# A change to a kernel

A Trainium2 kernel in Tile. Each change is traced through the code before it is run; then its result is given, and at the end why.

## The inputs

From the reference program:

~~~python
D_MODEL = 2048
BATCH = 1
SEQ = 256
DEPTH = 1
GDN_HEADS = 8
GDN_HEAD_DIM = 128
GDN_WIDTH = GDN_HEADS * GDN_HEAD_DIM
GDN_CONV = 4
GDN_CHUNK = 64
MOBA_HEADS = 8
MOBA_HEAD_DIM = 128
MOBA_WIDTH = MOBA_HEADS * MOBA_HEAD_DIM
MOBA_BLOCK = 256
MOBA_TOPK = 3
MOBA_QBLOCK = 64
ROPE_THETA = 500000.0
ROPE_DIM = MOBA_HEAD_DIM // 4
D_FF = 5632
FFN_CONV = 3
NORM_EPS = 1e-6
NEG_INF = -1e30
IN_SPLITS = (3 * GDN_WIDTH, GDN_HEADS, GDN_HEADS, GDN_WIDTH, 3 * MOBA_WIDTH, D_MODEL, D_MODEL)
IN_DIM = sum(IN_SPLITS)
kernel_name = "hybrid_gdn_moba_convffn"
_drawn_inputs = setup_inputs
def setup_inputs(seed: int = 0) -> dict:
    key = jax.random.key(seed)
    ks = jax.random.split(key, 20)
    f32 = jnp.float32
    L = DEPTH
    def nrm(k, shape, scale):
        return jax.random.normal(k, shape, f32) * scale
    x = nrm(ks[0], (BATCH, SEQ, D_MODEL), 1.0)
    positions = jnp.broadcast_to(jnp.arange(SEQ, dtype=jnp.int32), (BATCH, SEQ))
    ln1 = 1.0 + nrm(ks[1], (L, D_MODEL), 0.02)
    w_in = nrm(ks[2], (L, D_MODEL, IN_DIM), D_MODEL ** -0.5)
    gdn_conv = nrm(ks[3], (L, GDN_CONV, 3 * GDN_WIDTH), GDN_CONV ** -0.5)
    gdn_a_log = jnp.log(jax.random.uniform(ks[4], (L, GDN_HEADS), f32, 1.0, 16.0))
    dt = jnp.exp(jax.random.uniform(ks[5], (L, GDN_HEADS), f32, math.log(1e-3), math.log(1e-1)))
    gdn_dt_bias = dt + jnp.log(-jnp.expm1(-dt))
    gdn_norm = 1.0 + nrm(ks[6], (L, GDN_HEAD_DIM), 0.02)
    w_branch_a = nrm(ks[7], (L, GDN_WIDTH, D_MODEL), GDN_WIDTH ** -0.5)
    w_branch_b = nrm(ks[8], (L, MOBA_WIDTH, D_MODEL), MOBA_WIDTH ** -0.5)
    w_out = nrm(ks[9], (L, D_MODEL, D_MODEL), D_MODEL ** -0.5)
    ln2 = 1.0 + nrm(ks[10], (L, D_MODEL), 0.02)
    w_up = nrm(ks[11], (L, D_MODEL, 2 * D_FF), D_MODEL ** -0.5)
    ffn_conv = nrm(ks[12], (L, FFN_CONV, 2 * D_FF), FFN_CONV ** -0.5)
    ffn_conv_bias = nrm(ks[13], (L, 2 * D_FF), 0.01)
    w_down = nrm(ks[14], (L, D_FF, D_MODEL), D_FF ** -0.5)
    final_norm = 1.0 + nrm(ks[15], (D_MODEL,), 0.02)
    return {"x": x, "positions": positions, "ln1": ln1, "w_in": w_in, "gdn_conv": gdn_conv,
            "gdn_a_log": gdn_a_log, "gdn_dt_bias": gdn_dt_bias, "gdn_norm": gdn_norm,
            "w_branch_a": w_branch_a, "w_branch_b": w_branch_b, "w_out": w_out, "ln2": ln2,
            "w_up": w_up, "ffn_conv": ffn_conv, "ffn_conv_bias": ffn_conv_bias,
            "w_down": w_down, "final_norm": final_norm}
def setup_inputs(seed=0):
    import zlib
    import numpy as np
    out = dict(_drawn_inputs(seed))
    spreads = {}
    factors = {'ln1': 4.473, 'gdn_norm': 8.0, 'ln2': 13.867, 'ffn_conv_bias': 27.179, 'final_norm': 7.54}
    for name, (base, spread) in spreads.items():
        noise = np.random.default_rng([zlib.crc32(name.encode()), seed]).standard_normal(out[name].shape)
        drawn = base * np.exp(spread * noise) if base else spread * noise
        out[name] = jnp.asarray(drawn.astype(out[name].dtype))
    for name, factor in factors.items():
        out[name] = (out[name] * factor).astype(out[name].dtype)
    return out
~~~

## The kernel

This version passes the check below. Parts that the changes do not touch are left out, as marked.

~~~python
import math
from contextlib import ExitStack, nullcontext
from fractions import Fraction
import numpy as np
import concourse.bass as bass
import concourse.tile as tile
from concourse import mybir
from concourse._compat import with_exitstack
F32 = mybir.dt.float32
F32R = mybir.dt.float32r
I32 = mybir.dt.int32
AF = mybir.ActivationFunctionType
ALU = mybir.AluOpType
AX = mybir.AxisListType
PSUM = bass.MemoryType.PSUM
P = 128
T = 256
D = 2048
KD = D // P
H = 8
KB = H
DFF = 5632
NF = DFF // P
EPS = 1e-6
# ... lines 25 to 35 stand in the diff
]
def const_array():
    c = {}
    i = np.arange(P)
    c["ident"] = np.eye(P)
    c["nm"] = np.where(i[None, :] >= i[:, None], 0.0, -1e30)
    c["mb"] = np.kron(np.eye(4), np.ones((32, 32)))
    rows = np.zeros((16, 8, 2, 80))
    for r in range(16):
        rows[:, r // 2, :, r % 2 * 32 + r] = 1.0
    c["rows"] = rows
# ... lines 47 to 52 left out
def pi_parts(scale, n):
    out = []
    two_pi = Fraction("6.283185307179586476925286766559005768394338798750211641949889")
    rest = two_pi * Fraction(scale)
    for i in range(n - 1):
        e = math.floor(math.log2(float(rest))) - 11
        q = Fraction(2) ** e
        part = (rest // q) * q
        out.append(float(part))
        rest -= part
    out.append(float(np.float32(float(rest))))
    return out
@with_exitstack
# ... lines 66 to 72 stand in the diff
        def __getattr__(self, op):
            f = getattr(self.eng, op)
            def run(*args, **kw):
                n = max([a.free_size() for a in (*args, *kw.values()) if hasattr(a, "free_size")], default=0)
# ... lines 77 to 89 stand in the diff
    wpool = wst.enter_context(tc.tile_pool(name="wpool", bufs=2))
    def r3(t, b):
        return t.rearrange("p (a b) -> p a b", b=b)
    def mmg(ps, pairs, start=True, stop=True, **kw):
# ... lines 94 to 114 stand in the diff
            step(jobs, jobs[0])
    spent, mark = [0], [None]
    stream, made, gone, due, passed = [], [], set(), [0], [0]
    def pump():
        while len(made) < min(due[0], 2 * len(stream)):
            n, h = divmod(len(made), 2)
            if n > 1 and (n - 2, h) not in gone:
                return
            t = stream[n]
            if h == 0 and "raw" not in t:
                t["raw"] = fetch(t["src"])
            with tc.issue_after(t["after"]) if "after" in t else nullcontext():
                made.append(load_half(t["raw"], h, **t["how"]))
    taken = [0]
    def take():
        n = taken[0]
        taken[0] += 1
        due[0] = 2 * n + 4
        passed[0] = 0
        pump()
        return n, made[2 * n:2 * n + 2]
    def main_mm(ps, a, b, start, stop):
        mark[0] = pe.matmul(ps, a, b, start=start, stop=stop, skip_group_check=True).ins
        passed[0] += b.free_size()
        if passed[0] >= 6144:
            due[0] = 2 * taken[0] + 3
# ... lines 141 to 147 left out
    def split(hi, lo, src):
        highs.append(act.copy(hi, src))
# ... lines 150 to 154 left out
    def halves(at, into=None):
        return into or [wpool.tile([P, HALF + 64], F32R, name=t, tag=t, bufs=4)[:, at:at + HALF] for t in ("wh", "wl")]
    def fetch(src):
        raw = wpool.tile([P, 2048], F32, name="wraw", tag="wraw", bufs=3)
        sp.dma_start(raw, src)
        return raw
    def load_w(src, into=(None, None), piece=HALF, raw=None, at=0):
        raw = raw or fetch(src)
        return [load_half(raw, h, piece, at, into[h]) for h in range(2)]
    def load_half(raw, h, piece=HALF, at=0, into=None):
        wh, wl = halves(at, into)
        for o in range(0, HALF, piece):
            lows.append(split(wh[:, o:o + piece], wl[:, o:o + piece], raw[:, h * HALF + o:h * HALF + o + piece]))
# ... lines 168 to 178 left out
    class Parts:
        def __init__(self, pool, kt, name, turned=0, **kw):
            self.kt = kt
            self.flat = pool.tile([P, kt * 2 * T + turned * (64 + len(TURNED) * T)], F32R, name=name, **kw)
# ... lines 183 to 190 left out
    def psum_pools(mm, sd):
        if pst[2]:
            pst[2].close()
        pst[2] = ExitStack()
        pst[0] = pst[2].enter_context(tc.tile_pool(name="ps_mm", bufs=mm, space=PSUM, reuse_waits="tile"))
        pst[1] = pst[2].enter_context(tc.tile_pool(name="ps_sd", bufs=sd, space=PSUM, reuse_waits="tile"))
# ... lines 197 to 201 left out
    def block(ps, j, nw, x, kt, k0=0, k1=None, turn=False):
        n, w = nw
        for k in range(k0, k1 or kt):
            o = (k + (j * kt if kt == H else 0)) * P
            wh, wl = cut(w, o, P)
            for w_, a in ((wh, 0), (wh, 1), (wl, 0)):
                main_mm(ps[:, j], w_, x.one(k, a, turn), j == k == a == 0 and w_ is wh,
                        k == kt - 1 and w_ is wl)
            if (o + P) % HALF == 0:
                gone.add((n, o // HALF))
    def chunk(x, kt, name, steps=((0, 0, None), (1, 0, None)), c=None):
        ps = mmt("ps_" + name)
        ws = {}
# ... lines 215 to 221 stand in the diff
        for j, k0, k1 in steps:
            if j not in ws:
                ws[j] = take()
            block(ps, j, ws[j], x, kt, k0, k1, bool(again) and name in ("gdn", "z", "moba"))
        return ps
    def join(dst, ps, r):
        with tc.high_priority():
            dve.tensor_tensor(dst, ps, r, op=ALU.mult)
    def scaled(xv, lnv, k, x, eng=None):
        for j in range(xv.shape[1]):
            if eng is dve:
# ... lines 233 to 247 left out
    hp = hst.enter_context(tc.tile_pool(name="hp", bufs=1, side="right"))
    hc = Parts(hp, KD, "hc", 1, tag="hc")
    gts = [keep.tile([P, 2, T], F32, name=f"gt{c}") for c in range(2)]
    front = ExitStack()
    fk = front.enter_context(tc.tile_pool(name="fk", bufs=1))
    n1 = ExitStack()
    g = n1.enter_context(tc.tile_pool(name="n1", bufs=1, side="right"))
# ... lines 255 to 257 left out
    xs, ws = xw[:, :, :T], xw[:, :, T:]
    steps = [(k, k + 1) for k in range(6)] + [(k, k + 2) for k in range(6, KD, 2)]
    for a, e in steps:
# ... lines 261 to 263 left out
        sp.dma_start(first[:, o[0]:o[1]], w_first[:, o[0]:o[1]])
    sp.dma_start(vc, vec)
# ... lines 266 to 271 left out
    for a, e in steps:
# ... lines 273 to 276 left out
        lows.append(split(*wv, ws[:, a:e]))
# ... lines 278 to 293 left out
    sp.dma_start(wbd, w_bd)
    bd = fk.tile([16, 2], F32, name="bd")
    sp.dma_start(bd, bdv)
    cwv = fk.tile([P, 24, 4], F32, name="cwv")
    sp.dma_start(cwv, convw)
    csize = sum(n for _, n in CONST_FIELDS)
    ct = fk.tile([P, csize], F32, name="ct")
    sp.dma_start(ct, cst)
# ... lines 302 to 314 left out
    again.append(True)
# ... lines 316 to 328 left out
    def tiles(srcs, **how):
        for t in srcs:
            stream.append({"src": t, "how": how})
    def values(gr):
        tiles([w_mv[2 * gr + q] for q in range(4)], at=PLACE["v"])
    for gr in range(4):
        for a in range(0 if gr else 2, 4):
            tiles(pair(w_gdn, 4 * gr + a), at=24)
        if gr == 3:
            values(2)
        for a in range(2):
            tiles(pair(w_moba, 2 * gr + a), at=24)
        if gr == 0:
            values(0)
    stream[0]["after"] = summed.ins
    stream[1]["after"] = turned_over.ins
    for c in range(16):
        tiles(pair(w_gate, c), at=24)
    for c in range(8):
        tiles([w_ba[c], w_bb[c]], at=24)
    for c in range(8):
        tiles(pair(w_o, c), at=24, piece=HALF if c else 512)
    for c in range(NF):
        tiles([w_up[c], w_up[NF + c]], at=24)
    z0 = fk.tile([16, T], F32, name="z0")
    beta = z0
    with tc.issue_after(rooted.ins):
        act.copy(z0, s[:16, :])
    ea = fk.tile([16, 1], F32, name="ea")
    gc = fk.tile([16, T], F32, name="gc")
    CS = fk.tile([P, 2, P], F32, name="CS")
    cols = fk.tile([P, 7, 16], F32, name="cols")
    n1.close()
# ... lines 362 to 378 stand in the diff
        dve.tensor_scalar(ang, ang, C["invf"], None, op0=ALU.mult)
        qn = m.tile([P, 32], F32, name="qn", tag="s_")
        MAGIC = 1.5 * 2 ** 23
        def turns(src, scale):
            with late():
                dve.tensor_scalar(qn, src, 1.0 / (2 * math.pi * scale), MAGIC, op0=ALU.mult, op1=ALU.add)
            dve.tensor_scalar(qn, qn, -MAGIC, None, op0=ALU.add)
        def less(dst, part):
            dve.scalar_tensor_tensor(dst, qn, -part, dst, op0=ALU.mult, op1=ALU.add)
        lo1 = m.tile([P, 32], F32, name="lo1", tag="pT_")
        lo2 = m.tile([P, 32], F32, name="lo2", tag="pT_")
# ... lines 390 to 412 left out
        less(ang, f1)
        less(ang, f2)
        less(ang, f3)
        dve.tensor_scalar(ang, ang, 3.1415925, -3.1415925, op0=ALU.min, op1=ALU.max)
        cs = m.tile([P, 2, 32], F32, name="cs_", tag="s_")
        act.activation(cs[:, 1], ang, AF.Sin)
        act.activation(cs[:, 0], ang, AF.Sin, scale=0.5)
        yield
        dve.tensor_tensor(cs[:, 0], cs[:, 0], cs[:, 0], op=ALU.mult)
        dve.tensor_scalar(cs[:, 0], cs[:, 0], -2.0, 1.0, op0=ALU.mult, op1=ALU.add)
# ... lines 423 to 429 stand in the diff
    def decay():
        nz, ez, den, sv, s2, pv, spv, gt = (m.tile([16, T], F32, name=n, tag=t) for n, t in (
            ("nz", "qk0"), ("ez", "qk0"), ("den", "qk1"), ("sv", "qk1"), ("s2", "s_"), ("pv", "s_"),
            ("spv", "pT_"), ("gt", "pT_")))
        for o in (32, 64, 96):
            dve.tensor_tensor(z0, z0, s[o:o + 16, :], op=ALU.add)
        yield
        dve.tensor_tensor(z0, z0, R1[:16, :], op=ALU.mult)
        zb = gc
        dve.tensor_scalar(zb, z0, bd[:, 0:1], None, op0=ALU.add)
# ... lines 440 to 456 left out
        yield
        dve.scalar_tensor_tensor(pv, pv, 1.0, sv, op0=ALU.add, op1=ALU.mult)
        dve.tensor_scalar(spv, zb, 0.0, None, op0=ALU.max)
        dve.scalar_tensor_tensor(spv, pv, 2.0, spv, op0=ALU.mult, op1=ALU.add)
        yield
        dve.tensor_scalar(gt, spv, ea, -1.0, op0=ALU.mult, op1=ALU.mult)
        for i in range(2):
            dve.tensor_tensor_scan(gc[:, i * P:(i + 1) * P], ones[:16, :], gt[:, i * P:(i + 1) * P], 0.0,
                                   op0=ALU.mult, op1=ALU.add)
        yield
# ... lines 467 to 472 stand in the diff
        pt = sdt("pt_cols")
        pt_.append(pt)
        for i in range(2):
            pe.transpose(pt[:, i * 16:i * 16 + 16], gc[:, i * P:(i + 1) * P], ident[:16, :16])
            pe.transpose(pt[:, 48 + i * 16:64 + i * 16], beta[:, i * P:(i + 1) * P], ident[:16, :16])
        pe.transpose(pt[:, 32:48], rem, ident[:16, :16])
        for i in range(2):
            pe.transpose(pt[:, 80 + 16 * i:96 + 16 * i], R1[:16, i * P:(i + 1) * P], ident[:16, :16])
    def turned_out():
# ... lines 482 to 488 stand in the diff
            un = g.tile([P, 2, T], F32, name="un", bufs=1)
            join(un, ps, R1b)
            return un
        if now:
            flushed(quick)
            un_ = begin()
        def turns():
            un = un_ if now else begin()
            joined.append(ps)
            yield
# ... lines 499 to 507 left out
            if to is None:
# ... lines 509 to 512 left out
    def soon(f):
# ... lines 514 to 516 left out
        quick.append(turns())
    dG = dr.tile([16, T], F32, name="dG", bufs=1)
    dS = dr.tile([2, 32, T], F32, name="dS", bufs=1)
    S1 = fk.tile([P, 2, P], F32, name="S1")
    S2 = fk.tile([P, 2, P], F32, name="S2")
    UB = fk.tile([P, 2, 2, P], F32, name="UB")
    for t in (S1, S2, UB):
        pool.memset(t, 0.0)
    def dram(t, offset, *ap):
        return bass.AP(tensor=t.tensor, offset=t.offset + offset, ap=[list(x) for x in ap])
    def wait(n):
        for _ in range(n):
            yield
    def late():
        return tc.issue_after(lows[-1].ins)
# ... lines 532 to 537 stand in the diff
        act.activation(sq, kq[:, 1], AF.Square)
        yield
        kqh = g.tile([P, 2, 2, T], F32R, name="kqh", bufs=1)
        kql = g.tile([P, 2, 2, T], F32R, name="kql", bufs=1)
        split(kqh, kql, kq)
        yield
        pq = sdt("ssq")[:, :P]
        for c, (i, j) in enumerate(((0, 0), (0, 1), (1, 0), (1, 1))):
            pe.matmul(pq[32 * c:32 * c + 32], ones[:, :32], sq[:, j, i * P:(i + 1) * P], start=True, stop=True,
                      skip_group_check=True)
        yield
        act.copy(sq[:, 0, :P], pq)
        p0 = []
        for j in range(2):
            p0.append(r3(sdt("g0"), T))
# ... lines 553 to 556 left out
        if left:
            turned_in(left[0])
        yield
        st = gl.tile([P, 8, 4], F32, name="st", bufs=3)
# ... lines 561 to 563 left out
        if left:
            turned_out()
            left.clear()
# ... lines 567 to 569 left out
                dve.scalar_tensor_tensor(jk, d[j], 1.0, ident, op0=ALU.mult, op1=ALU.mult,
                                         accum_out=st[:, 1, 2 * i + j:2 * i + j + 1])
        norms(0, [p0[j][:, 0, :P] for j in range(2)])
        yield
        norms(1, [p1[:, j, 0, :] for j in range(2)])
        dve.tensor_scalar(st[:, 0, :], pq[:, ::32], EPS, P * EPS, op0=ALU.add, op1=ALU.mult)
        dve.tensor_scalar(st[:, 3, :], st[:, 1, :], EPS, None, op0=ALU.add)
        dve.reciprocal(st[:, 3, :], st[:, 3, :])
        dve.tensor_tensor(st[:, 3, :].rearrange("p (a b) -> p a b", b=2),
                          st[:, 3, :].rearrange("p (a b) -> p a b", b=2), cols[:, 3:5, h0:h0 + 2], op=ALU.mult)
        for j in range(2):
# ... lines 581 to 587 stand in the diff
            gv = gam[:, j, 0:2, :].rearrange("p a b -> p (a b)")
            dve.scalar_tensor_tensor(aq0[:, j], p0[j], st[:, 3, j:j + 1], gv[:, None, :].to_broadcast([P, 2, T]),
                                     op0=ALU.mult, op1=ALU.mult)
        rt2 = gl.tile([P, 2, 2], F32, name="rt2")
        for j in range(2):
            for b in range(2):
                o = slice(64 * b, 64 * b + 64)
                act.activation(rt2[64 * j:64 * j + 64, :, b], st[o, 1, j::2], AF.Sqrt, bias=epst[o])
        yield
        for j in range(2):
            dve.scalar_tensor_tensor(aq1[:, j], p1[:, j], st[:, 3, 2 + j:3 + j],
                                     gam[:, j, 2:3, :].to_broadcast([P, 2, P]), op0=ALU.mult, op1=ALU.mult)
        pvt = r3(sdt("pvt"), P)
        for i in range(2):
# ... lines 602 to 607 stand in the diff
                act.mul(vb[:, i, b], pvt[:, 2 * i + b], rt2[:, i, b:b + 1])
# ... lines 609 to 631 stand in the diff
            if i % 3 == 2:
                yield
        X0, Xm, X1 = Xd[:, 0, :, :16], r3(X[:, :64], 32)[:, :, 16:], Xd[:, 1, :, :16]
        dX = dr.tile([16, 256], F32, name="dX")
        pool.dma_start(dX.rearrange("q (a r c) -> (q a) r c", r=2, c=16), X1)
        yield
        while 2 * len(seen) < h0:
            yield
        for q in range(4):
# ... lines 641 to 663 stand in the diff
        pool.dma_start(E.rearrange("p e i c -> p (e i) c"), dram(dE, 0, (32, P), (4096, 4), (1, 32)))
# ... lines 665 to 680 stand in the diff
        yield
        seen.append(h0)
# ... lines 683 to 693 stand in the diff
                act.mul(UB[64 * j:64 * j + 32, :, b, 64 * j + 32:64 * j + 64], pu[o:o + 32], -1.0)
        yield
        u = gl.tile([P, 4, P], F32, name="u", bufs=1)
        def apart(i, b, pw):
            for j in range(2):
                act.copy(u[64 * b:64 * b + 64, 2 * i + j, :], pw[64 * j:64 * j + 64, :])
        for i in range(2):
            p0_ = sdt("w0")[:, :P]
            pe.matmul(p0_, UB[:, i, 0], vb[:, i, 0], start=True, stop=True)
            yield
            w0 = gl.tile([P, P], F32, name="w0", bufs=1)
            act.copy(w0, p0_)
            apart(i, 0, p0_)
            yield
            pz = sdt("z0")[:, :P]
# ... lines 709 to 715 stand in the diff
            apart(i, 1, p1_)
            yield
            if i == 0:
                pr = r3(sdt("r1"), P)
                for j in range(2):
                    pe.matmul(pr[:, j, :], aq0[:, j, 0, P:], u[:, j, :], start=True, stop=True)
                yield
                for j in range(2):
# ... lines 724 to 731 stand in the diff
            mmg(po[:, 2 + j, :], [(aq0[:, j, 1, P:], u[:, j, :]), (aq1[:, j, 1, :], u[:, 2 + j, :])])
        yield
        ot = gl.tile([P, 4, P], F32, name="ot", bufs=1)
        for p in range(4):
            act.activation(ot[:, p], po[:, p], AF.Square, accum_out=st[:, 4, p:p + 1])
        yield
        dve.scalar_tensor_tensor(st[:, 5, :], st[:, 4, :], 1.0 / P, st[:, 0, :], op0=ALU.mult, op1=ALU.add)
        yield
        act.activation(st[:, 6, :], st[:, 5, :], AF.Sqrt)
        yield
        dve.reciprocal(st[:, 7, :], st[:, 6, :])
# ... lines 743 to 749 stand in the diff
                pe.transpose(pot[:, j, i * P:(i + 1) * P], ot[:, 2 * i + j, :], ident)
        yield
        yv = ya[:, h0:h0 + 2, :]
        dve.scalar_tensor_tensor(yv, pot, gnv, yv, op0=ALU.mult, op1=ALU.mult)
    def moba(h0, q, k, v):
        X_ = m.tile([P, 2, P], F32, name="X_", bufs=1)
        Xc = m.tile([P, 2, P], F32, name="Xc", bufs=1)
        Xs = m.tile([P, 2, P], F32, name="Xs", bufs=1)
        def each(f):
            for a, t in enumerate((q, k)):
                for b in range(2):
                    f(t[16 * b:16 * b + 16].rearrange("p j t -> p (j t)"), b, slice(64 * a, 64 * a + 64))
# ... lines 762 to 775 stand in the diff
            pe.matmul(ps[:, :T], q[:, j, P:], k[:, j, :], start=True, stop=True)
            pe.matmul(ps[:, T:T + P], q[:, j, :P], k[:, j, :P], start=True, stop=True)
            pss.append(ps)
        yield
        def largest(j):
            s_ = m.tile([P, 3 * P], F32, name="s_")
            mx = m.tile([P, 4], F32, name="mx")
            dve.tensor_tensor(s_, pss[j][:, :3 * P], C["nm3"], op=ALU.add)
            dve.tensor_reduce(mx[:, 0:1], s_[:, :T], axis=AX.X, op=ALU.max)
            dve.tensor_reduce(mx[:, 1:2], s_[:, T:], axis=AX.X, op=ALU.max)
            dve.tensor_scalar(mx[:, 0:2], mx[:, 0:2], -ATT_SCALE, None, op0=ALU.mult)
            ss.append(s_)
            mxs.append(mx)
        def exps(j):
            s_, mx = ss[j], mxs[j]
            act.activation(s_[:, :T], s_[:, :T], AF.Exp, bias=mx[:, 0:1], scale=ATT_SCALE, accum_out=mx[:, 2:3])
            act.activation(s_[:, T:], s_[:, T:], AF.Exp, bias=mx[:, 1:2], scale=ATT_SCALE, accum_out=mx[:, 3:4])
        def share(j):
            s_, mx = ss[j], mxs[j]
            dve.reciprocal(mx[:, 2:4], mx[:, 2:4])
            dve.tensor_scalar(s_[:, :T], s_[:, :T], mx[:, 2:3], None, op0=ALU.mult)
            dve.tensor_scalar(s_[:, T:], s_[:, T:], mx[:, 3:4], None, op0=ALU.mult)
        largest(0)
        yield
        largest(1)
# ... lines 801 to 811 stand in the diff
            pp = sdt("pT")
            pe.transpose(pp[:, 0:P], s_[:, T:], ident)
            pe.transpose(pp[:, P:T], s_[:, 0:P], ident)
            pe.transpose(pp[:, T:T + P], s_[:, P:T], ident)
            pps.append(pp)
        yield
        for j in range(2):
# ... lines 819 to 825 stand in the diff
            pe.matmul(py[:, j, :], v[:, 0, j * P:(j + 1) * P], pT[:, :T], start=True, stop=False,
                      skip_group_check=True)
            pe.matmul(py[:, j, P:], v[:, 1, j * P:(j + 1) * P], pT[:, T:], start=False, stop=True,
# ... lines 829 to 837 stand in the diff
        kq = g.tile([P, 2, 2, T], F32, name="kq", bufs=1)
        v = g.tile([P, 4, 2 * 64], F32, name="v", bufs=1)
        vt = g.tile([P, 2, T], F32, name="vt", bufs=1)
# ... lines 841 to 848 stand in the diff
                yield from conv_turns(kq[:, 0], ps_k0, 8 + h0, now=False)
                while not pv_:
                    yield
                yield from conv_turns(vt, pv_[0], 16 + h0, vd, now=False)
                convs.clear()
                convs.append(False)
            pv_ = []
            quick.append(first_convs())
            pv_.append(chunk(hc, KD, "gdn"))
        else:
            for a, t in enumerate((kq[:, 1], kq[:, 0], vt)):
                quick.append(conv_turns(t, chunk(hc, KD, "gdn"), 8 * a + h0, vd if a == 2 else None))
        yv = ya[:, h0:h0 + 2, :]
        if gr == 0:
            need(1)
        join(yv, chunk(hc, KD, "z"), R1b)
        soon(lambda: act.activation(yv, yv, AF.Silu))
        bg.append(gdn(h0, kq, v))
        if gr == 0:
            bg.append(rotary())
        if gr == 3:
            sp.dma_start(ffv, ffw)
    def queries(gr):
        qk = []
        for a in range(2):
            if gr == 0:
                need(2 + a)
            ps = chunk(hc, KD, "moba")
            t = m.tile([P, 2, T], F32, name=f"qk{a}")
            join(t, ps, R1b)
            qk.append(t)
        return qk
    def values_of():
        ps = [mmt("ps_v").rearrange("p a b -> p (a b)") for _ in range(2)]
        for q_ in range(4):
            n, w = take()
# ... lines 885 to 898 left out
    def attend(gr, qk, v4):
        bg.append(moba(2 * gr, *qk, v4[:, :, (gr % 2) * T:(gr % 2 + 1) * T]))
# ... lines 901 to 903 left out
    attend(0, qk, v4)
    delta(1)
    attend(1, queries(1), v4)
    delta(2)
    qk = queries(2)
    delta(3)
    v4 = values_of()
    attend(2, qk, v4)
    attend(3, queries(3), v4)
    def gate(c, t):
        join(t, chunk(hc, KD, "gate", c=c), R1b)
# ... lines 915 to 934 stand in the diff
        yc.append(Parts(yp, H, "yc" + nm_))
        for i in range(4):
            s = slice(2 * i, 2 * i + 2)
            act.copy(yc[-1].two(2 * i, 0), t[:, s])
            low(yc[-1].two(2 * i, 0), yc[-1].two(2 * i, 1), t[:, s], pool)
    front.close()
    m_st = ExitStack()
    m = m_st.enter_context(tc.tile_pool(name="mp", bufs=1, reuse_waits="tile"))
    m.tile([P, 8], F32, name="before_mc")
# ... lines 944 to 950 stand in the diff
            pool.tensor_tensor(gts[c], bts[0], bts[1], op=ALU.add)
            split(mc.two(2 * c, 0), mc.two(2 * c, 1), gts[c])
            continue
        for j in range(2):
            join(bts[1][:, j], ps[:, j], gts[8 + c][:, j])
            with tc.high_priority():
                dve.tensor_tensor(gts[c][:, j], bts[0][:, j], bts[1][:, j], op=ALU.add)
                split(mc.one(2 * c + j, 0), mc.one(2 * c + j, 1), gts[c][:, j])
    y_st.close()
    bk = ExitStack()
    bkeep = bk.enter_context(tc.tile_pool(name="bkeep", bufs=1, side="right", reuse_waits="tile"))
    bp = ExitStack()
    b = bp.enter_context(tc.tile_pool(name="b", bufs=2, reuse_waits="tile"))
    xst = ExitStack()
    xp = xst.enter_context(tc.tile_pool(name="xp", bufs=1, side="right", reuse_waits="tile"))
# ... lines 966 to 969 left out
    for c in range(8):
        steps = ((0, 0, KD - 2), (1, 0, 8), (0, KD - 2, KD), (1, 8, KD))
        ps = chunk(mc, KD, "wo", c=c, **({} if c else dict(steps=steps)))
        if c % 2 == 0:
            xb = b.tile([P, 4, T], F32, name="xb")
            sp.dma_start(xb, xT[:, 2 * c:2 * c + 4, :])
# ... lines 976 to 990 left out
    bp.close()
    m_st.close()
    b = bk.enter_context(tc.tile_pool(name="b2", bufs=2, reuse_waits="tile"))
# ... lines 994 to 998 left out
    xst.close()
    ak = bk.enter_context(tc.tile_pool(name="ak", bufs=1, side="right", reuse_waits="tile"))
    acts = ak.tile([P, NF, T], F32, name="acts")
    for c in range(NF):
        ps = chunk(h2, KD, "up", c=c)
        un = b.tile([P, 2, T], F32, name="unf")
        join(un, ps, R2b)
# ... lines 1006 to 1017 left out
    pst[2].close()
    ps_d = ctx.enter_context(tc.tile_pool(name="ps_d", bufs=1, space=PSUM, reuse_waits="tile"))
# ... lines 1020 to 1024 left out
    LAST = 4
# ... lines 1026 to 1032 left out
    for k in range(NF):
        last = k >= NF - LAST
        ab = LAST if last else 2
        ah = b.tile([P, T], F32R, name="ah", tag="ah" + "L" * last, bufs=ab)
        al = b.tile([P, T], F32R, name="al", tag="al" + "L" * last, bufs=ab)
# ... lines 1038 to 1041 left out
        if not last:
# ... lines 1043 to 1047 left out
    for i in range(2):
# ... lines 1049 to 1051 left out
        for q, (n, o, w_) in enumerate(pieces):
            for k in range(NF - LAST, NF):
                down(i, n, k, k == NF - 1, o, w_)
            if o == 0:
                scr = b.tile([P, 512], F32, name="scr")
                ots.append(b.tile([P, 512], F32, name="ot_", bufs=5))
# ... lines 1058 to 1060 left out
            if q == len(pieces) - 2:
                dve.tensor_reduce(sm[:, 5:6], sm[:, :q + 1], axis=AX.X, op=ALU.add)
# ... lines 1063 to 1065 left out
        for n in (1, 3, 2, 0):
# ... lines 1067 to 1073 left out
            (act if n in (1, 2) else sp).dma_start(out[i * P:(i + 1) * P, c], ots[n])
    bk.close()
    hst.close()
    wst.close()
# ... lines 1078 to 1080 left out
def kernel(x, positions, ln1, w_in, gdn_conv, gdn_a_log, gdn_dt_bias, gdn_norm, w_branch_a, w_branch_b,
           w_out, ln2, w_up, ffn_conv, ffn_conv_bias, w_down, final_norm):
    import concourse.bacc as bacc
    from concourse.bass_utils import run_bass_kernel_spmd
    def cols(v):
        return np.asarray(v).reshape(-1, P).T
    def by_group(*ws):
        n = ws[0].shape[0] // 2
        return np.stack([w.reshape(n, 2, P, -1) for w in ws], axis=1).reshape(2 * n * len(ws), P, -1)
# ... lines 1090 to 1092 left out
    W = H * P
    o = 3 * W + 16
    z_ = blocks(w_in[:, o:o + W])
    o += W
    mq, mk = (blocks(w_in[:, o + i * W:o + (i + 1) * W]) for i in range(2))
    mv = w_in[:, o + 2 * W:o + 3 * W]
    o += 3 * W
    xT = x[0].T.reshape(KD, P, T).transpose(1, 0, 2)
    ln1c = cols(np.asarray(ln1)[0])
    w_gdn = by_group(*(blocks(w_in[:, i * W:(i + 1) * W]) for i in range(3)), z_)
    first = np.concatenate([xT] + [w.reshape(P, KD, P) for w in w_gdn[:4]], axis=2).reshape(P, -1)
    arrays = {
        "first": np.concatenate([ln1c, first], axis=1),
        "xT": xT,
        "pos": np.tile(np.asarray(positions).reshape(8, 32), (16, 1)),
# ... lines 1108 to 1114 left out
        "w_bd": w_in[:, 3 * W:3 * W + 16].reshape(KD, P, 16).transpose(1, 0, 2),
# ... lines 1116 to 1127 left out
    for name, a in arrays.items():
        a = np.ascontiguousarray(a)
        ins[f"in_{name}"] = a
        args.append(nc.dram_tensor(f"in_{name}", a.shape, mybir.dt.from_np(a.dtype), kind="ExternalInput").ap())
    args.append(nc.dram_tensor("out_0", (T, D), F32, kind="ExternalOutput").ap())
# ... lines 1133 to 1136 left out
~~~

## The check

Each version is built for the chip and then run in the instruction-level simulator with its race detector on. The run must end, and the outputs must be finite and agree with the reference within bounds. A version can fail by a data race, a semaphore race, a deadlock, NaN or inf, wrong values, a read of memory that it has not written, or a refusal by the build. The simulator fills memory that was never written with NaN and refuses most reads of bytes that still belong to an earlier tile. Tile gives a tile its slot at its first write; tiles of one tag take their slots in the order in which the code first writes them, while other ready work may be reordered; a deadlock over slots is found when the kernel is built.

## Change 1, to the kernel above

~~~diff
--- before.py
+++ after.py
@@ -25,11 +25,14 @@
 EVERY = 1700
 ROOM = 2300
 TABLE = 1220
+ISSUE = 560
+MORE = 11
+LAND = 5200
 TABLES = (AF.Exp, AF.Sigmoid, AF.Silu, AF.Sqrt, AF.Sin)
 PLACE = {"v": 8}
 TURN = 48
 TURNED = (11,)
-KICKS = {"gate": (7,), "up": (1, 23)}
+KICKS = {"gate": (7,), "br": (0,), "up": (1, 23)}
 ATT_SCALE = 128 ** -0.5
 CONST_FIELDS = [
     ("ident", 128), ("nm", 128), ("mb", 4 * 32), ("nm3", 3 * 128), ("invf", 1), ("rows", 160),
@@ -66,7 +69,7 @@
 def layer_kernel(ctx: ExitStack, tc: tile.TileContext, w_first, xT, pos, cst, vec, convw, ffw, bdv,
                  w_gdn, w_bd, w_moba, w_mv, w_gate, w_ba, w_bb, w_o, w_up, w_dn, fnorm, out):
     nc = tc.nc
-    pe, pool, sp = nc.tensor, nc.gpsimd, nc.sync
+    pe, sp = nc.tensor, nc.sync
     class Metered:
         def __init__(self, eng, name, per, each):
             self.eng, self.name, self.per, self.each, self.table = eng, name, per, each, None
@@ -77,13 +80,14 @@
                 if op == "reciprocal":
                     n *= 6
                 if op == "dma_start":
-                    n = 0
+                    n = ISSUE
                 func = [a for a in (*args, *kw.values()) if isinstance(a, type(AF.Exp)) and a in TABLES]
                 extra = TABLE if func and func[0] != self.table else 0
                 self.table = func[0] if func else self.table
                 met(self.name, n * self.per + self.each, extra)
                 return f(*args, **kw)
             return run
+    pool = Metered(nc.gpsimd, "pool", 1.0, 0)
     act, dve = Metered(nc.scalar, "act", 0.87, 110), Metered(nc.vector, "dve", 1.03, 60)
     keep = ctx.enter_context(tc.tile_pool(name="keep", bufs=1))
     wst = ExitStack()
@@ -94,21 +98,27 @@
         n = len(pairs)
         for i, (a, b) in enumerate(pairs):
             pe.matmul(ps, a, b, start=(start and i == 0), stop=(stop and i == n - 1), **kw)
-    quick, bg, load, clock, ready = [], [], {"dve": 0.0, "act": 0.0}, [0.0], {}
+    quick, bg, load, clock, ready = [], [], {"dve": 0.0, "act": 0.0, "pool": 0.0}, [0.0], {}
     def met(name, n, more=0.0):
         load[name] += n + more
+    def landed():
+        return clock[0] + load["pool"] + LAND
     def step(jobs, it):
         old = dict(load)
-        if next(it, bg) is bg:
+        said = next(it, bg)
+        if said is bg:
             jobs.remove(it)
-        ready[id(it)] = clock[0] + max([load[e] for e in load if load[e] > old[e]], default=0.0)
+        ready[id(it)] = clock[0] + max([load[e] for e in ("dve", "act") if load[e] > old[e]], default=0.0)
+        if said == "land":
+            ready[id(it)] = max(ready[id(it)], landed())
     def tick():
+        print(taken[0], [int(v) for v in load.values()], len(quick), len(bg))
         clock[0] += EVERY
         for e in load:
             load[e] = max(load[e] - EVERY, 0.0)
         for jobs, most, soon_ in ((quick, ROOM + 1000, EVERY), (bg, ROOM, 0)):
             for it in list(jobs):
-                if max(load.values()) < most and ready.get(id(it), 0.0) <= clock[0] + soon_:
+                if max(load["dve"], load["act"]) < most and ready.get(id(it), 0.0) <= clock[0] + soon_:
                     step(jobs, it)
     def flushed(jobs):
         while jobs:
@@ -215,7 +225,7 @@
         if kt == H:
             ws = dict.fromkeys(range(2), take())
         if c in KICKS.get(name, ()):
-            ws[0] = take()
+            ws[0] = ws.get(0) or take()
             idle = sdt("kick")
             for _ in range(3):
                 pe.matmul(idle[:, :P], ws[0][1][0][0][:, :P], x.one(0, 0)[:, :P], start=True, stop=True)
@@ -362,17 +372,18 @@
     ya = fk.tile([P, H, T], F32, name="ya")
     yb = fk.tile([P, H, T], F32, name="yb")
     gl_st = ExitStack()
+    dr = gl_st.enter_context(tc.tile_pool(name="dr", bufs=2, space=bass.MemoryType.DRAM))
     gl = gl_st.enter_context(tc.tile_pool(name="gl", bufs=2, reuse_waits="tile"))
     m_st = ExitStack()
     m = m_st.enter_context(tc.tile_pool(name="m", bufs=2, reuse_waits="tile"))
     gdn_st = ExitStack()
-    dr = gdn_st.enter_context(tc.tile_pool(name="dr", bufs=2, space=bass.MemoryType.DRAM))
     g = gdn_st.enter_context(tc.tile_pool(name="g", bufs=2, side="right", reuse_waits="tile"))
     def rotary():
         while not left:
             yield
         posi = m.tile([P, 32], I32, name="posi", tag="pT_")
-        sp.dma_start(posi, pos)
+        pool.dma_start(posi, pos)
+        yield "land"
         ang = m.tile([P, 32], F32, name="ang", tag="s_")
         with late():
             dve.tensor_copy(ang, posi)
@@ -423,7 +434,7 @@
         for a in range(2):
             for j in range(2):
                 pool.dma_start(dram(dS, a * 32 * T + j * T, (2 * T, 16), (1, T)), cs[:, a])
-        yield from wait(2)
+        yield "land"
         for a in range(2):
             pool.dma_start(CS[:, a], dram(dS, a * 32 * T, (0, 2), (P, 64), (1, P)))
         turned.append(True)
@@ -467,6 +478,7 @@
         pool.dma_start(dG, gc)
         rem = m.tile([16, P], F32, name="rem", tag="qk0")
         dve.tensor_scalar(rem, gc[:, :P], gc[:, P - 1:P], -1.0, op0=ALU.subtract, op1=ALU.mult)
+        yield "land"
         left.append(rem)
     pt_ = []
     def turned_in(rem):
@@ -482,7 +494,7 @@
         pt = pt_.pop()
         dve.tensor_copy(cols.rearrange("p a b -> p (a b)"), pt[:, :112])
         dve.tensor_scalar(cols[:, 0:2, :].rearrange("p a b -> p (a b)"), pt[:, :32], -1.0, None, op0=ALU.mult)
-    left, early, ended, joined, turned, seen = [], [], [], [], [], []
+    left, early, ended, joined, turned, seen, clear = [], [], [], [], [], [], []
     order_st = ExitStack()
     def conv_turns(t, ps, b0, to=None, now=True):
         def begin():
@@ -532,6 +544,7 @@
     def gdn(h0, kq, v):
         while h0 == 0 and (not left or convs[0]):
             yield
+        print("job", h0, "starts at", taken[0])
         gam = g.tile([P, 2, 3, P], F32, name="gam", bufs=1)
         pool.dma_start(gam[:, :, 0:2, :].rearrange("p j a b -> p j (a b)"), dram(dG, (8 + h0) * T, (0, P), (T, 2), (1, T)))
         sq = g.tile([P, 2, T], F32, name="sqq", bufs=1)
@@ -581,7 +594,7 @@
             c = 8 + h0 + j
             for q, a in enumerate((0, 2, 1)):
                 act.activation(gam[:, j, q, :], gam[:, j, q, :], AF.Exp, bias=cols[:, a, c:c + 1])
-        yield from wait(2)
+        yield
         aq0 = gl.tile([P, 2, 2, T], F32, name="aq0")
         aq1 = gl.tile([P, 2, 2, P], F32, name="aq1")
         for j in range(2):
@@ -602,6 +615,7 @@
             for b in range(2):
                 pe.transpose(pvt[:, 2 * i + b, :], v[:, 2 * i + b, :], ident)
         yield
+        clear.append(h0)
         vb = gl.tile([P, 2, 2, P], F32, name="vb")
         for i in range(2):
             for b in range(2):
@@ -609,23 +623,25 @@
         dA = dr.tile([4, P + 1, P], F32, name="dA")
         pool.dma_start(dA[0:2, :P].rearrange("j s c -> s j c"), aq0[:, :, 0, :P])
         pool.dma_start(dA[2:4, :P].rearrange("j s c -> s j c"), aq1[:, :, 0, :])
-        X = g.tile([P, 160], F32, name="X", bufs=1)
+        while 2 * len(early) < h0:
+            yield
+        X = gl.tile([P, 160], F32, name="X", bufs=1)
         pool.tensor_copy(X, C["rows"])
-        yield from wait(2)
+        yield "land"
         dC = dr.tile([16, 32, 32], F32, name="dC")
         for e in range(2):
             pool.dma_start(dC[8 * e:8 * e + 8], dram(dA, e * 32 * (P + 1), (64 * (P + 1), 8), (P, 32), (1, 32)))
-        yield from wait(2)
-        Xa = g.tile([P, 33 * 32], F32, name="Xa", bufs=1)
+        yield "land"
+        Xa = gl.tile([P, 33 * 32], F32, name="Xa", bufs=1)
         pool.dma_start(Xa[:, :1024], dram(dC, 0, (1024, 16), (0, 8), (1, 1024)))
-        yield from wait(4)
+        yield "land"
         pool.memset(r3(Xa, 33)[:, :, 0:1], -1.0)
-        yield from wait(2)
+        yield
         Xd = X.rearrange("p (e x) -> p e x", e=2)[:, :, :64].rearrange(
             "p e (r c) -> p e r c", c=32)
         Ad = Xa.rearrange("p (e x) -> p e x", e=2)[:, :, :512].rearrange("p e (m c) -> p e m c", c=32)
         for i in range(1, 16):
-            tm = g.tile([P, 2, 2, 16], F32, name="tm", tag="tm", bufs=1)
+            tm = gl.tile([P, 2, 2, 16], F32, name="tm", tag="tm", bufs=1)
             dve.tensor_tensor(tm[:, :, :, :i + 1], Xd[:, :, :, :i + 1],
                               Ad[:, :, None, :i + 1, i].to_broadcast([P, 2, 2, i + 1]), op=ALU.mult)
             dve.tensor_reduce(Xd[:, :, :, i], tm[:, :, :, :i + 1], axis=AX.X, op=ALU.add, negate=True)
@@ -641,23 +657,24 @@
             pool.dma_start(S1[32 * q:32 * q + 32, :, 32 * q:32 * q + 32],
                            dram(dA, q * 64 * (P + 1) + 32, (P, 32), (2 * (P + 1) * P, 2), (1, 32)))
         def rows(dst, w, a, neg):
-            tm = g.tile([P, 2, 16, 16], F32, name="tw", tag="tm", bufs=1)
+            tm = gl.tile([P, 2, 16, 16], F32, name="tw", tag="tm", bufs=1)
             dve.tensor_tensor(tm, w[:, :, None, :].to_broadcast([P, 2, 16, 16]),
                               a.rearrange("p m c -> p c m")[:, None].to_broadcast([P, 2, 16, 16]), op=ALU.mult)
             dve.tensor_reduce(dst, tm, axis=AX.X, op=ALU.add, negate=neg)
-        W = g.tile([P, 2, 16], F32, name="W", bufs=1)
+        W = gl.tile([P, 2, 16], F32, name="W", bufs=1)
         rows(W, X0, r3(Xa[:, :512], 32)[:, :, 16:], True)
-        yield
-        Xr = g.tile([P, 16, 16], F32, name="Xr", bufs=1)
+        yield "land"
+        Xr = gl.tile([P, 16, 16], F32, name="Xr", bufs=1)
         pool.dma_start(Xr.rearrange("p m c -> p (m c)"), dram(dX, 0, (256, 16), (0, 8), (1, 256)))
-        yield from wait(5)
+        yield "land"
         rows(Xm, W, Xr, False)
         yield
         dE = dr.tile([16, 32, 32], F32, name="dE")
         for e in range(2):
             pool.dma_start(dram(dE, 512 * e, (1024, 16), (64, 8), (1, 64)), X[:, 64 * e:64 * e + 64])
         early.append(h0)
-        yield from wait(2)
+        print("job", h0, "early at", taken[0])
+        yield "land"
         E = gl.tile([P, 2, 2, 32], F32, name="E", bufs=1)
         while 2 * len(ended) < h0:
             yield
@@ -665,16 +682,15 @@
         for j in range(2):
             pool.dma_start(S2[64 * j:64 * j + 64, :, 64 * j:64 * j + 64],
                            dram(dA, j * (P + 1) * P + 64, (P, 64), (2 * (P + 1) * P, 2), (1, 64)))
-        yield from wait(2)
+        yield "land"
+        Et = gl.tile([P, 2, 32], F32, name="Et", bufs=1)
+        dve.transpose(Et, E[:, 0])
         for b in range(2):
             for q in range(4):
                 pool.dma_start(UB[32 * q:32 * q + 32, :, b, 32 * q:32 * q + 32],
                                dram(dE, q % 2 * 8192 + q // 2 * 2048 + b * 1024, (32, 32), (4096, 2), (1, 32)))
             yield
-        yield from wait(2)
-        Et = gl.tile([P, 2, 32], F32, name="Et", bufs=1)
-        dve.transpose(Et, E[:, 0])
-        yield from wait(2)
+        there = landed()
         py = r3(sdt("py")[:, :64], 32)
         for i in range(2):
             pe.matmul(py[:, i], S1[:, i], Et[:, i], start=True, stop=True)
@@ -683,11 +699,13 @@
         Y = gl.tile([P, 2, 4, 32], F32, name="Y", bufs=1)
         dve.tensor_tensor(Y, py[:, :, None, :].to_broadcast([P, 2, 4, 32]),
                           r3(C["mb"], 32)[:, None].to_broadcast([P, 2, 4, 32]), op=ALU.mult)
-        yield from wait(2)
+        yield
         pu = r3(sdt("pu")[:, :64], 32)
         for i in range(2):
             pe.matmul(pu[:, i], Y[:, i].rearrange("p a b -> p (a b)"), E[:, 1, i], start=True, stop=True)
         yield
+        while clock[0] < there:
+            yield
         for j in range(2):
             for b in range(2):
                 o = 64 * j + 32 * b
@@ -709,7 +727,7 @@
             pe.matmul(pz, S2[:, i], w0, start=True, stop=True)
             yield
             dve.tensor_tensor(vb[:, i, 1], vb[:, i, 1], pz, op=ALU.subtract)
-            yield from wait(2)
+            yield
             p1_ = sdt("w1")[:, :P]
             pe.matmul(p1_, UB[:, i, 1], vb[:, i, 1], start=True, stop=True)
             yield
@@ -724,8 +742,9 @@
                     for b in range(2):
                         o = slice(64 * j, 64 * j + 64)
                         dve.tensor_tensor(vb[o, 1, b], vb[o, 1, b], pr[64 * b:64 * b + 64, j, :], op=ALU.subtract)
-                yield from wait(2)
+                yield
         ended.append(h0)
+        print("job", h0, "ended at", taken[0])
         po = r3(sdt("po"), P)
         for j in range(2):
             pe.matmul(po[:, j, :], aq0[:, j, 1, :P], u[:, j, :], start=True, stop=True)
@@ -743,7 +762,7 @@
         yield
         for p in range(4):
             act.mul(ot[:, p], po[:, p], st[:, 7, p:p + 1])
-        yield from wait(2)
+        yield
         pot = r3(sdt("pot"), T)
         for i in range(2):
             for j in range(2):
@@ -762,14 +781,14 @@
         while not turned:
             yield
         each(lambda t, b, o: pool.dma_start(X_[o, b], t))
-        yield from wait(4)
+        yield "land"
         dve.tensor_tensor(Xc, X_, CS[:, 0:1, :].to_broadcast([P, 2, P]), op=ALU.mult)
         for b in range(2):
             dve.tensor_tensor(Xs[:, b], X_[:, 1 - b], CS[:, 1], op=ALU.mult)
         dve.tensor_tensor(Xc[:, 0], Xc[:, 0], Xs[:, 0], op=ALU.subtract)
         dve.tensor_tensor(Xc[:, 1], Xc[:, 1], Xs[:, 1], op=ALU.add)
         each(lambda t, b, o: pool.dma_start(t, Xc[o, b]))
-        yield from wait(4)
+        yield "land"
         ss, pss, mxs = [], [], []
         for j in range(2):
             ps = sdt("sc")
@@ -801,11 +820,11 @@
         yield
         exps(0)
         exps(1)
-        yield from wait(2)
+        yield
         share(0)
         yield
         share(1)
-        yield from wait(2)
+        yield
         pps = []
         for j in range(2):
             s_ = ss[j]
@@ -819,7 +838,7 @@
             pT = m.tile([P, 3 * P], F32, name="pT_")
             act.copy(pT, pps[j][:, :3 * P])
             ss[j] = pT
-        yield from wait(2)
+        yield
         py = r3(sdt("py_b"), T)
         for j in range(2):
             pT = ss[j]
@@ -829,9 +848,11 @@
                       skip_group_check=True)
         yield
         act.copy(yb[:, h0:h0 + 2, :], py)
+        print("att", h0, "ended", taken[0])
     convs = [True]
     def need(n):
         while len(joined) < n:
+            print("forced")
             step(quick, quick[0])
     def delta(gr):
         h0 = 2 * gr
@@ -841,8 +862,9 @@
         vd = v.rearrange("p b (j c) -> p j b c", c=64)
         if gr == 0:
             order_st.enter_context(tc.manual_schedule(engines={
-                mybir.EngineType.DVE, mybir.EngineType.Activation, mybir.EngineType.Pool}))
-            load.update(dve=2400.0, act=0.0)
+                mybir.EngineType.DVE, mybir.EngineType.Activation, mybir.EngineType.Pool,
+                mybir.EngineType.PE}))
+            load.update(dve=2400.0, act=0.0, pool=0.0)
             bg.append(decay())
             def first_convs():
                 yield from conv_turns(kq[:, 1], ps_q0, h0, now=False)
@@ -915,20 +937,28 @@
         soon(lambda: act.activation(t, t, AF.Sigmoid))
     for c in range(2):
         gate(c, gts[c])
-    while len(early) < 4:
+    while len(clear) < 4:
+        print("flush early")
         tick()
     gdn_st.close()
     y_st = ExitStack()
     gp = y_st.enter_context(tc.tile_pool(name="gp", bufs=1, side="right", reuse_waits="tile"))
-    more = gp.tile([P, 14, 2, T], F32, name="gts")
-    gts += [more[:, c] for c in range(14)]
-    for c in range(2, 16):
+    more = gp.tile([P, MORE, 2, T], F32, name="gts")
+    gts += [more[:, c] for c in range(MORE)]
+    for c in range(2, 2 + MORE):
         gate(c, gts[c])
     while quick or bg:
+        print("flush")
         tick()
-    order_st.close()
     m_st.close()
     gl_st.close()
+    gq = y_st.enter_context(tc.tile_pool(name="gq", bufs=1, side="right", reuse_waits="tile"))
+    last = gq.tile([P, 14 - MORE, 2, T], F32, name="gtl")
+    gts += [last[:, c] for c in range(14 - MORE)]
+    for c in range(2 + MORE, 16):
+        gate(c, gts[c])
+    flushed(quick)
+    order_st.close()
     yp = y_st.enter_context(tc.tile_pool(name="yp", bufs=1, side="right", reuse_waits="tile"))
     yc = []
     for t, nm_ in ((ya, "a"), (yb, "b")):
@@ -944,7 +974,7 @@
     mc = Parts(m, KD, "mc")
     for c in range(8):
         bts = [yp.tile([P, 2, T], F32, name="bt", bufs=3) for _ in range(2)]
-        join(bts[0], chunk(yc[0], H, "br"), gts[c])
+        join(bts[0], chunk(yc[0], H, "br", c=2 * c), gts[c])
         ps = chunk(yc[1], H, "br")
         if c < 7:
             join(bts[1], ps, gts[8 + c])
~~~

### Trace

1. Hunks in order.
- Constants `ISSUE`, `MORE`, `LAND`; `KICKS` gains `"br": (0,)`.
- `pool` becomes a `Metered` wrapper over `nc.gpsimd`; a metered `dma_start` counts 560.
- `load` gains `"pool"`; `landed()` is added; `step` honours a yielded `"land"`; `tick` prints and gates on dve and act.
- The kick reuses `ws.get(0)`.
- DRAM pool `dr` moves from `gdn_st` to `gl_st`.
- `posi` is loaded from the Pool queue; several waits become `"land"` or a single yield.
- gdn: `clear` list; `X`, `Xa`, `tm`, `W`, `Xr` move from `g` to `gl`, behind a new `early` guard; `Et` is transposed before the UB loads; a `there` loop is added.
- moba: waits changed, prints added.
- `manual_schedule` now includes PE.
- Gate phase: `g` closes on `clear`; `gp` holds 11 gate tiles and `gq` holds 3; `order_st` closes later; the first branch chunk gets `c=2 * c`.

2. Does the wrapper find everything it needs? `pool = Metered(nc.gpsimd, "pool", 1.0, 0)` comes after the class. `met` reads `load[name]` only when called, and `load` has key `"pool"`. The reset `load.update(dve=2400.0, act=0.0, pool=0.0)` keeps the key. Instructions are returned by `return f(*args, **kw)`, so they are unchanged. `taken`, which `tick` prints, is assigned before any main matmul runs. The parameter named `pool` in `Parts.__init__` is local.

3. Can a builder loop spin for ever? `while clock[0] < there: yield` needs the clock to move, and only `tick` moves it. The gdn jobs sit in `bg`. The printed `flushed(quick)` touches only quick jobs, and `tick` adds 1700 per call. With an empty pool load, 5200 takes 4 ticks. `load["pool"]` also falls by 1700 per tick, and `landed()` is finite. The new guard `while 2 * len(early) < h0` passes at once for h0=0; h0=2 waits for one entry and h0=6 for three. Each earlier job reaches `early.append(h0)` without needing a later one: its `seen` wait is on earlier jobs, and `ended` comes after `early`. It closes.

4. Do data dependencies need the removed waits? `yield "land"` and the single yields only choose the emission point. The reads remain tile reads: `posi` by `dve.tensor_copy(ang, posi)`, `Xa` by `Ad`, `E` by `dve.transpose(Et, E[:, 0])`. Tile adds the semaphores. Moving `posi` to the Pool queue is a plain I32 copy with no cast or transpose, which GpSimd may issue. `Et` now precedes the UB loads, but E's load stands above both, and `Et` is [128,2,32] in SBUF on both sides.

5. Are the single-buffer tiles moved to `gl` safe under in-order engines? Job 2 writes `X` after `early` has job 0's entry. Job 0's last reads are the `dE` copies from `X`, just above `early.append(h0)`. `Xa`, `W`, `Xr` and both `tm` forms are last read in `rows(Xm, W, Xr, False)`, also earlier. So every slot reuse is emitted after the old reader. `Et` stands behind the `ended` guard, and its old reader (`py`) precedes `ended.append`.

6. Is `g` closed too early? `clear.append(h0)` follows the `pvt` transposes, the last reads of `v`. `gam` is last read in the `aq1` multiply, `kq` before that, and `sq` by the `ssq` work. The five later scratch tiles now come from `gl`. With four entries in `clear` no printed `g` tile is still to be used. `dA`, `dC`, `dX`, `dE` and `dG` stay alive, since `dr` closes with `gl_st`, after `while quick or bg`. It closes.

7. Space in the gate phase: `gp` is 11·2·256·4 = 22528 B, against 28672 B before. `gl` gains X 640, Xa 4224, tm 2048, W 128 and Xr 1024, which is 8064 B. The net is +1920 B over the old gate phase. Is that known to fit? The gdn phase keeps its old sum, as the 8064 B only changed pools. Its old `g` held at least kq 4096, v 2048, vt 2048, un 2048, sqq 2048, gam 3072, kqh 4096, kql 4096 and the 8064: 31616 B. The new gate phase needs 8064+22528 = 30592 B in that room, which is 1024 B less. Later `gq` adds 6144 B, but only after `m_st.close()` and `gl_st.close()`. Then `gp` plus `gq` is 28672 B, as before `yp`.

8. Gate indices: `gts` starts with 2, then 11, then 3. The loops run 2..12 and 13..15, and `gts[8 + c]` reaches 15. The sigmoids put on `quick` are emitted by `flushed(quick)` before `order_st.close()`. Closing m, gl: m was opened after gl, so the left side unwinds in order.

9. Kick: `c=2 * c` gives 0, 2, ..., 14, and only 0 is in `(0,)`. With kt == H, `ws[0]` already holds the one `take()`, and `ws.get(0) or take()` keeps it, so the stream is not advanced twice. For gate and up, `ws` is empty and a take happens as before. `ws[0][1][0][0][:, :P]` is `wh`, and `x.one(0, 0)` is written by `act.copy(yc[-1].two(2 * i, 0), ...)`. The idle result goes to its own `sdt` tile.

10. PE in manual order is the serious change. Can a PSUM first write wait for a reader that itself waits for later PE work? That needs more live PSUM tiles of one tag than slots at one emission point. A blocked transpose would then hold back main matmuls whose weight slots `split` needs, and in-order DVE or ACT would stop. The gdn front holds `pq`, two `p0` and `p1`, plus `pt_cols` in job 0. moba holds two `sc`; the tail holds one or two (`po`, `pot`). The calls to `psum_pools` and the body of `sdt` are left out, so the slot count is unknown.

11. Do those phases meet? A chunk streams 2·16·3·256 = 24576 columns, about 10 µs at 2.4 GHz, so about 6 ticks if `tick` comes every 1700 ns (its call is left out). moba waits two lands, about 8 ticks, before `sc`. gdn(2) starts at the end of `delta(1)`, 12 ticks before moba(2) is appended. gdn(4) starts about 24 ticks after moba(2). gdn(6) starts before `values_of`, and moba(4) after it. The fronts appear apart from the `sc` pairs. A front beside an earlier tail remains possible at about 5 or 6 tiles.

12. Two-slot `aq0` and `vb`: job h0=4 writes the third `aq0`, so job 0 must have emitted its `po` matmuls. Between the two starts lie about 14 chunks, roughly 84 ticks. Job 0 needs about 7 lands at 4 ticks plus some 35 steps, near 65. For h0=6 against h0=2 the gap is 12 chunks, about 72 ticks. That is tighter, and load gating could stretch it, but the printed lines show no certain overlap; the new single yields shorten the tail.

13. Numerics are untouched: no operand, scale or accumulation flag changes. The sets of matmuls and their start flags are the same; PE order now equals code order, in which each PSUM group is already complete before its reader.

14. No certain fault emerges. The riskiest access is a shared slot under the in-order PE. For the moved tiles `while 2 * len(early) < h0` closes it; for PSUM and the two-slot tiles the margin rests on emission timing, and a miss would be a deadlock at build. The space sum closes by comparison with the gdn phase. The forecast is a pass, with deadlock as the main alternative.

Verdict before the run: it passes the check (chance of passing: 68 in 100).

### Result

The version passed the check.

## Why change 1 passed

A near version deadlocked:

~~~text
DeadlockException: Deadlock detected!
Tile X_3276 (needed by I-3277, InstTensorCopy from kernel.py::87) is waiting for a slot of tag 'X' (without tag= or offset=, a tile's tag is its name) of pool 'g' (bufs=1); all of that tag's slots are held by X_2304.
Tile wraw_3743 (needed by I-3744, InstDMACopy from kernel.py::168) is waiting for a slot of tag 'wraw' (without tag= or offset=, a tile's tag is its name) of pool 'wpool' (bufs=3); all of that tag's slots are held by wraw_3494, wraw_3567, wraw_3656.
If the tiles on a line above must be live at the same time, raise bufs= for their tag or give some of them another tag.
[cut]
~~~

From that version to this one (the hunks that bear on the fault; 4 others are left out):

~~~diff
--- before.py
+++ after.py
@@ -615,4 +616,5 @@
                 pe.transpose(pvt[:, 2 * i + b, :], v[:, 2 * i + b, :], ident)
         yield
+        clear.append(h0)
         vb = gl.tile([P, 2, 2, P], F32, name="vb")
         for i in range(2):
@@ -622,5 +624,7 @@
         pool.dma_start(dA[0:2, :P].rearrange("j s c -> s j c"), aq0[:, :, 0, :P])
         pool.dma_start(dA[2:4, :P].rearrange("j s c -> s j c"), aq1[:, :, 0, :])
-        X = g.tile([P, 160], F32, name="X", bufs=1)
+        while 2 * len(early) < h0:
+            yield
+        X = gl.tile([P, 160], F32, name="X", bufs=1)
         pool.tensor_copy(X, C["rows"])
         yield "land"
@@ -629,5 +633,5 @@
             pool.dma_start(dC[8 * e:8 * e + 8], dram(dA, e * 32 * (P + 1), (64 * (P + 1), 8), (P, 32), (1, 32)))
         yield "land"
-        Xa = g.tile([P, 33 * 32], F32, name="Xa", bufs=1)
+        Xa = gl.tile([P, 33 * 32], F32, name="Xa", bufs=1)
         pool.dma_start(Xa[:, :1024], dram(dC, 0, (1024, 16), (0, 8), (1, 1024)))
         yield "land"
@@ -638,5 +642,5 @@
         Ad = Xa.rearrange("p (e x) -> p e x", e=2)[:, :, :512].rearrange("p e (m c) -> p e m c", c=32)
         for i in range(1, 16):
-            tm = g.tile([P, 2, 2, 16], F32, name="tm", tag="tm", bufs=1)
+            tm = gl.tile([P, 2, 2, 16], F32, name="tm", tag="tm", bufs=1)
             dve.tensor_tensor(tm[:, :, :, :i + 1], Xd[:, :, :, :i + 1],
                               Ad[:, :, None, :i + 1, i].to_broadcast([P, 2, 2, i + 1]), op=ALU.mult)
@@ -654,12 +658,12 @@
                            dram(dA, q * 64 * (P + 1) + 32, (P, 32), (2 * (P + 1) * P, 2), (1, 32)))
         def rows(dst, w, a, neg):
-            tm = g.tile([P, 2, 16, 16], F32, name="tw", tag="tm", bufs=1)
+            tm = gl.tile([P, 2, 16, 16], F32, name="tw", tag="tm", bufs=1)
             dve.tensor_tensor(tm, w[:, :, None, :].to_broadcast([P, 2, 16, 16]),
                               a.rearrange("p m c -> p c m")[:, None].to_broadcast([P, 2, 16, 16]), op=ALU.mult)
             dve.tensor_reduce(dst, tm, axis=AX.X, op=ALU.add, negate=neg)
-        W = g.tile([P, 2, 16], F32, name="W", bufs=1)
+        W = gl.tile([P, 2, 16], F32, name="W", bufs=1)
         rows(W, X0, r3(Xa[:, :512], 32)[:, :, 16:], True)
         yield "land"
-        Xr = g.tile([P, 16, 16], F32, name="Xr", bufs=1)
+        Xr = gl.tile([P, 16, 16], F32, name="Xr", bufs=1)
         pool.dma_start(Xr.rearrange("p m c -> p (m c)"), dram(dX, 0, (256, 16), (0, 8), (1, 256)))
         yield "land"
@@ -934,5 +938,5 @@
     for c in range(2):
         gate(c, gts[c])
-    while len(early) < 4:
+    while len(clear) < 4:
         print("flush early")
         tick()
~~~

The easiest place to break was the single `X` slot under manual order. `pool.tensor_copy(X, C["rows"])` is a Pool instruction, and Pool runs in code order. The earlier job's last reads of its `X` are the `dE` copies, also issued from Pool. If the next job emits its first write of `X` before those copies, the write waits for a release that stands behind it on the same queue.

In this version `while 2 * len(early) < h0` holds the emission back. `early.append(h0)` comes just after the `dE` copies, so the old readers already precede the new write.

The near version has `X = g.tile(... bufs=1)` with no such guard. Its message says `X_3276`, needed by I-3277, waits for the one slot held by `X_2304`. The stalled `wraw_3743` is likely downstream, through weight splits on in-order engines; the message does not print that chain. Moving `X` to `gl` keeps `bufs=1`, so the move alone gives no second slot; guard without move was not run. The move serves the earlier close of `g` on `clear`.

The deciding rule, first write takes the slot in code order, comes from the check's description, with the manual order from the code.

On a chip. No chip run of this version is shown, and a pass in the simulator leaves that open.

The trace in hindsight. The forecast was right. Step 5 decided it: it placed the new write of `X` after the old job's `dE` copies through the `early` guard.

Step 5 is false where it says "`Xa`, `W`, `Xr` and both `tm` forms are last read in `rows(Xm, W, Xr, False)`": `Xa` is last read in the earlier `rows(W, X0, ...)`, still before `early.append(h0)`. Step 13 is false in "The sets of matmuls and their start flags are the same": the `br` kick adds three idle matmuls.

Steps 10 to 12 rested on left-out PSUM slot counts and estimated ticks. The pass settles that this build found no slot deadlock and that space sufficed.

To carry over. When interleaved jobs share a bufs=1 tile on an engine held to code order, check that a guard or the emission timing places every earlier job's last read of it before the next job's first write. Moving the tile to another pool with the same bufs adds no slot.
